# A change to a kernel

A Trainium2 kernel in raw Bass. Each change is traced through the code before it is run; then its result is given, and at the end why.

## The inputs

From the reference program:

~~~python
D_MODEL = 1024
BATCH = 1
SEQ = 256
DEPTH = 2
HEAD_DIM = 64
EPS = 1e-6
N_BRANCH = 3
CONV_WIDTH = D_MODEL
CONV_KERNEL = 31
RET_HEADS = 4
RET_QK_DIM = D_MODEL // RET_HEADS
RET_V_DIM = 2 * RET_QK_DIM
RET_CHUNK = 128
RET_THETA = 10000.0
ATTN_HEADS = D_MODEL // HEAD_DIM
ATTN_KV_HEADS = 4
ATTN_WINDOW = 128
ATTN_BLOCK = 128
ROPE_THETA = 500000.0
ROPE_DIM = HEAD_DIM // 4
IN_SPLITS = (
    2 * CONV_WIDTH,
    CONV_WIDTH,
    RET_HEADS * RET_QK_DIM,
    RET_HEADS * RET_QK_DIM,
    RET_HEADS * RET_V_DIM,
    RET_HEADS * RET_V_DIM,
    ATTN_HEADS * HEAD_DIM,
    ATTN_KV_HEADS * HEAD_DIM,
    ATTN_KV_HEADS * HEAD_DIM,
    ATTN_HEADS * HEAD_DIM,
    N_BRANCH * D_MODEL,
)
IN_WIDTH = sum(IN_SPLITS)
D_MIX = D_MODEL
N_Q_HEADS = 8
N_KV_HEADS = 2
GQA_GROUP = N_Q_HEADS // N_KV_HEADS
D_ATTN = N_Q_HEADS * HEAD_DIM
D_KV = N_KV_HEADS * HEAD_DIM
WINDOW = 128
ATT_BLOCK = 128
N_BUCKETS = 32
MAX_DISTANCE = 128
D_CONV = D_MIX // 4
CONV_WIDTH_2 = 3
def setup_inputs(seed=0):
    out = dict(first_inputs(seed))
    for name, value in second_inputs(seed + 1).items():
        if name != "x":
            out[name + "_2"] = value
    return out
def setup_inputs(seed=0):
    import zlib
    import numpy as np
    out = dict(_drawn_inputs(seed))
    spreads = {}
    factors = {'conv_b': 4.766,
     'conv_ln_g': 7.603,
     'conv_ln_b': 8.0,
     'q_norm_g': 8.0,
     'k_norm_g': 8.0,
     'attn_sink': 8.0,
     'norm1_g_2': 6.029,
     'norm2_g_2': 8.0,
     'q_norm_g_2': 8.0,
     'k_norm_g_2': 8.0,
     'attn_sink_2': 22.073,
     'sgu_b_2': 8.0,
     'out_norm_g_2': 6.944}
    for name, (base, spread) in spreads.items():
        noise = np.random.default_rng([zlib.crc32(name.encode()), seed]).standard_normal(out[name].shape)
        drawn = base * np.exp(spread * noise) if base else spread * noise
        out[name] = __import__('jax').numpy.asarray(drawn.astype(out[name].dtype))
    for name, factor in factors.items():
        out[name] = (out[name] * factor).astype(out[name].dtype)
    return out
~~~

## The kernel

This version passes the check below. Parts that the changes do not touch are left out, as marked.

~~~python
import numpy as np
from contextlib import ExitStack
import concourse.bass as bass
from concourse import mybir
F32 = mybir.dt.float32
F32R = mybir.dt.float32r
U32 = mybir.dt.uint32
ACT = mybir.ActivationFunctionType
ALU = mybir.AluOpType
AX = mybir.AxisListType
P = 128
DEPTH = 2
D = 1024
KT = D // P
T = 256
# ... lines 16 to 59 left out
        elif pair in (1, 4):
            wide("rq", RQ, pair // 3)
        elif pair in (2, 5):
# ... lines 63 to 130 left out
class Steps:
    def __init__(self, engine, sem):
        self.engine, self.sem, self.n = engine, sem, 0
# ... lines 134 to 137 left out
    def wait(self, n=None):
        self.engine.wait_ge(self.sem, self.n if n is None else n)
# ... lines 140 to 177 left out
def first_layer(nc, env, l, inp):
# ... lines 179 to 186 left out
    pb = arena(nc, env["base"], tag)
    n0, n1 = COFF["cosr"][0], COFF["iota"][0]
    CO, PA = env["const1"], env["par1"]
    pb.at[0] = env["base1"]
# ... lines 191 to 203 left out
    pb = arena(nc, env["ring_end"], tag)
# ... lines 205 to 234 left out
    with ExitStack() as cx:
        psA = cx.enter_context(nc.psum_tensor("f_psA" + tag, [P, 4, CH], F32))
# ... lines 237 to 242 left out
        S = {n: cx.enter_context(nc.semaphore("f_" + n + tag)) for n in names}
# ... lines 244 to 264 left out
        with nc.Block() as block:
            @block.sync
            def _(sp):
                for u in range(NRAW, U1 + NRAW):
                    if u == ADA_FROM - 4:
                        sp.wait_ge(G["c_out"], 16)
                        sp.dma_start(c_row[:, :], inp["c_row"]).then_inc(S["in_crow"], 16)
                    a = ada_tile(u + 1)
                    if a is not None:
# ... lines 274 to 277 left out
                        else:
                            sp.wait_ge(S["ada_done"], a - 1)
                        sp.dma_start(ada[a % 2], inp["ada"][l * HALF_MOD + a, :, :]).then_inc(S["in_ada"], 16)
                    if u == U1:
                        sp.wait_ge(S["ada_done"], HALF_MOD)
# ... lines 283 to 291 left out
                if l == 0:
                    sp.wait_ge(S["x_done"], 4)
# ... lines 294 to 468 left out
            def _(act):
                converted = env["heads"]
                def heads(upto):
                    while converted[0] <= g0 + min(upto, U1 + 1):
# ... lines 473 to 476 left out
                        nc.scalar.activation(w_hi[:, g % NW, :], raw[:, g % NRAW, :], ACT.Copy).then_inc(G["hi_ready"], 1)
# ... lines 478 to 483 left out
                def cast_heads(first, dst, banks):
                    for b in range(banks):
                        act.wait_ge(S["small_ready"], first + b + 1)
                        nc.scalar.activation(dst[:, 2 * b:2 * b + 2, :], psS[:, (first + b) % 4, :].rearrange("p (a n) -> p a n", a=2),
                                             ACT.Copy, scale=0.5).then_inc(S["act_hi"], 1)
                heads(0)
                act.wait_ge(G["in_pa"], 16 * (l + 1))
                for kt in range(KT):
                    act.wait_ge(S["small_ready"], small["norm"] + kt // 2 + 1)
                    nc.scalar.activation(h_hi[:, kt, :], psS[:, (small["norm"] + kt // 2) % 4, (kt % 2) * T:(kt % 2 + 1) * T],
                                         ACT.Copy, scale=par["norm_g"][:, kt:kt + 1]).then_inc(S["h_hi_ready"], 1)
                nc.scalar.activation(par["decay"], par["decay"], ACT.Exp).then_inc(S["decay_exp"], 1)
                asq = 0
                for s in steps:
# ... lines 498 to 524 left out
                    elif name == "out0":
                        act.wait_ge(S["m_sum"], j + 1)
                        act.wait_ge(G["unit_done"], done("g0", 3))
                        nc.scalar.activation(h_hi[:, 2 * j:2 * j + 2, :], mf[:, 2 * j:2 * j + 2, :], ACT.Copy, scale=0.5).then_inc(S["m_hi"], 1)
                    elif name == "final":
                        for t in range(NT):
                            act.wait_ge(S["x_done"], 2 * j + t + 1)
# ... lines 532 to 542 left out
                    elif name == "conv_gate":
                        act.wait_ge(S["conv_p"], 1)
                        act.wait_ge(G["unit_done"], done("out1b", 1))
                        nc.scalar.activation(a_hi[:, :, :], cy[:, :, :], ACT.Copy, scale=0.25).then_inc(S["act_hi"], 1)
                    elif name in ("tq", "tk"):
                        m = small[f"tq{j}" if name == "tq" else "tk"]
                        dst = qT if name == "tq" else kT
                        for b in range(2):
# ... lines 551 to 553 left out
                            nc.scalar.activation(dst[:, k:k + 2, :].rearrange("p a n -> p (a n)"), psS[:, (m + b) % 4, :], ACT.Copy).then_inc(S["small_read"], 1)
                    elif name == "rv":
                        act.wait_ge(G["unit_done"], g0 + s["u"] + s["nu"])
                        for t in range(NT):
                            act.wait_ge(S["acc_read"], n + t)
                            nc.scalar.activation(rv[:, j % 2, t, :], psA[:, (n + t) % 4, :], ACT.Copy).then_inc(S["acc_read"], 1)
# ... lines 560 to 573 left out
                    elif name == "attn_probs":
# ... lines 575 to 579 left out
                        for hh in range(2):
                            nc.scalar.activation(pt[:, hh, :], psS[:, 2 + hh, :], ACT.Copy).then_inc(S["pt_read"], 1)
# ... lines 582 to 615 left out
            def _(dve):
# ... lines 617 to 619 left out
                def modulation(u):
                    a = ada_tile(u)
                    if a is not None:
                        if a == 0:
                            dve.wait_ge(S["in_crow"], 16)
                        dve.wait_ge(S["in_ada"], 16 * (a + 1))
                        V.scalar_tensor_tensor(ada[a % 2], ada[a % 2], 1.0, c_row[:, :], ALU.mult, ALU.mult, accum_out=mod[:, l * HALF_MOD + a:l * HALF_MOD + a + 1]).then_inc(S["ada_done"], 1)
# ... lines 627 to 701 left out
                for s in steps:
# ... lines 703 to 712 left out
                    A = [psA[:, (n + t) % 4, :] for t in range(NT)]
                    if name == "glu_a":
                        dve.wait_ge(S["tanh_ready"], tanh_at[n - 1] + 1)
                        for f in range(2):
                            V.scalar_tensor_tensor(vpad[:, 2 * j + f, PADC:PADC + T], tmp[:, tanh_at[n - 1] % 4, f * T:(f + 1) * T], 1.0,
                                                   A[0][:, f * T:(f + 1) * T], ALU.add, ALU.mult).then_inc(S["acc_read"], 1)
                    elif name == "cgate":
                        dve.wait_ge(S["tanh_ready"], tanh_at[n] + 1)
                        V.scalar_tensor_tensor(cg[:, 2 * j:2 * j + 2, :].rearrange("p a n -> p (a n)"), tmp[:, tanh_at[n] % 4, :], 1.0,
                                               A[0], ALU.add, ALU.mult).then_inc(S["acc_read"], 1)
# ... lines 723 to 729 left out
                    elif name in ("aq", "akv"):
# ... lines 731 to 737 left out
                        for t in range(NT):
# ... lines 739 to 748 left out
                            V.tensor_tensor(x, A[t][:, 0:nh * 64].rearrange("p (h n) -> p h n", n=64), r, ALU.mult).then_inc(S["acc_read"], 1)
# ... lines 750 to 768 left out
                    elif name in ("out0", "out1a", "out1b", "out2"):
# ... lines 770 to 775 left out
                        if name == "out2":
                            V.scalar_tensor_tensor(m, g, 1.0, A[0], ALU.add, ALU.mult).then_inc(S["acc_read"], 1)
                        else:
                            w = part[:, j % 2, :]
                            V.scalar_tensor_tensor(w, g, 1.0, A[0], ALU.add, ALU.mult).then_inc(S["acc_read"], 1)
# ... lines 781 to 887 left out
                    elif name == "final":
                        dve.wait_ge(G["in_x"], 16 * (l + 2))
                        for t in range(NT):
# ... lines 891 to 895 left out
                            V.tensor_tensor(x, A[t], x, ALU.add).then_inc(S["x_done"], 1)
# ... lines 897 to 903 left out
def clear_sems(nc, S):
    nums = sorted(s.num for s in S.values())
    first = 0
    for i in range(1, len(nums) + 1):
        if i == len(nums) or nums[i] != nums[i - 1] + 1:
            nc.gpsimd.sem_clear(range(nums[first], nums[i - 1] + 1))
            first = i
def persistent(nc, env, cx, inp):
    pb = arena(nc, (nc.sbuf_base + 31) // 32 * 32)
# ... lines 913 to 976 left out
NE = 128
# ... lines 978 to 1032 left out
MODS = 48
# ... lines 1034 to 1036 left out
    pb = arena(nc, env["base1"])
# ... lines 1038 to 1050 left out
        S = {n: cx.enter_context(nc.semaphore("p_" + n)) for n in names}
# ... lines 1052 to 1100 left out
def second_mixer(nc, env, l, inp):
# ... lines 1102 to 1110 left out
    pb = arena(nc, env["base"], tag)
# ... lines 1112 to 1118 left out
    pb = arena(nc, env["peer_at"], tag)
# ... lines 1120 to 1132 left out
    pb = arena(nc, env["par2_at"] + 896, tag)
# ... lines 1134 to 1149 left out
    with ExitStack() as cx:
        psA = cx.enter_context(nc.psum_tensor("s_psA" + str(l), [P, 4, CH], F32))
# ... lines 1152 to 1157 left out
        S = {n: cx.enter_context(nc.semaphore("s_" + n + str(l))) for n in names}
# ... lines 1159 to 1165 left out
        with nc.Block() as block:
            @block.sync
            def _(sp):
# ... lines 1169 to 1178 left out
                for i in range(RING):
                    sp.dma_start(q_raw[:, i, :], inp["down"][l * ND + i, :, :]).then_inc(Q["raw" + str(i)], 16)
                sp.wait_ge(S["x_done"], 4)
                sp.dma_start(x_dram, Xr[:, :, :]).then_inc(G["x_out"], 16)
            @block.tensor
            def _(pe):
# ... lines 1185 to 1198 left out
                for s in steps:
# ... lines 1200 to 1202 left out
                    if kind in "BC":
# ... lines 1204 to 1206 left out
                        for f in range(2):
                            for kt in range(KT):
                                c = kt * 256
                                if kind == "B":
# ... lines 1211 to 1217 left out
                    elif kind == "A":
# ... lines 1219 to 1238 left out
                    elif kind == "H":
                        u, first = s["u"], name == "outb"
                        if first:
# ... lines 1242 to 1247 left out
                        for t in range(NT):
                            for k in range(4):
                                kt = 4 * first + k
                                for i, (x, w) in enumerate(fp32_pieces(a_hi, a_lo, wh, wl)):
                                    last = nc.tensor.matmul(psA[:, (n_out[j] + t) % 4, :], x[:, kt, t * P:(t + 1) * P], w[:, k * CH:(k + 1) * CH],
                                                            start=first and k == 0 and i == 0, stop=not first and k == 3 and i == 2)
                            if not first and j == 1 and t == 0:
# ... lines 1255 to 1321 left out
            def _(act):
                converted = env["heads"]
                def heads(upto):
                    while converted[0] <= g0 + min(upto, U2 - 1):
# ... lines 1326 to 1328 left out
                        nc.scalar.activation(w_hi[:, g % NW, :], raw[:, g % NRAW, :], ACT.Copy).then_inc(G["hi_ready"], 1)
# ... lines 1330 to 1336 left out
                for name, j in ACT2:
# ... lines 1338 to 1350 left out
                    elif name == "g1":
                        for b in range(2):
                            act.wait_ge(S["g1_ready"], b + 1)
                            nc.scalar.activation(g1[:, b * CH:(b + 1) * CH], psS[:, 2 + b, :], ACT.Copy).then_inc(S["g1_read"], 1)
# ... lines 1355 to 1366 left out
                    elif name == "probs":
# ... lines 1368 to 1370 left out
                        for hh in range(2):
                            nc.scalar.activation(pt[:, hh, :], psS[:, 2 + hh, 0:384], ACT.Copy).then_inc(S["pt_read"], 1)
# ... lines 1373 to 1382 left out
                    elif name == "conv_hi":
                        act.wait_ge(S["c_n"], 1)
                        for k in range(2):
                            nc.scalar.activation(a_hi[:, 4 + k, :], cy[:, k, :], ACT.Copy, scale=par["gain"][:, 4 + k:5 + k]).then_inc(S["a_hi_ready"], 1)
# ... lines 1387 to 1390 left out
                    elif name == "sgu_t":
                        act.wait_ge(S["small_ready"], small["ts"] + 1)
                        for kk in range(2):
                            nc.scalar.activation(a_hi[:, 6 + kk, :], psS[:, small["ts"] % 4, kk * T:(kk + 1) * T], ACT.Copy,
                                                 scale=par["gain"][:, 6 + kk:7 + kk]).then_inc(S["a_hi_ready"], 1)
                    elif name == "attn_t":
                        for i in range(2):
                            act.wait_ge(S["small_ready"], small["ta"] + i + 1)
                            for kk in range(2):
                                kt = 2 * i + kk
                                nc.scalar.activation(a_hi[:, kt, :], psS[:, (small["ta"] + i) % 4, kk * T:(kk + 1) * T], ACT.Copy,
                                                     scale=par["gain"][:, kt:kt + 1]).then_inc(S["a_hi_ready"], 1)
                    elif name == "out":
                        for t in range(NT):
                            act.wait_ge(S["x_done"], 2 * j + t + 1)
                            nc.scalar.activation(sq[:, 2 * j + t, :], Xr[:, t, j * CH:(j + 1) * CH], ACT.Square, scale=1.0 / 32,
                                                 accum_out=xss[:, 2 * j + t:2 * j + t + 1]).then_inc(G["x_sq"], 1)
                            if j == 1:
                                for i in ((1, 2), (0,))[t == 0]:
                                    act.wait_ge(Q["raw" + str(i)], 16)
                                    nc.scalar.activation(q_hi[:, i, :], q_raw[:, i, :], ACT.Copy).then_inc(Q["hi_ready"], 1)
# ... lines 1412 to 1434 left out
            def _(dve):
# ... lines 1436 to 1472 left out
                for name, j in DVE2:
# ... lines 1474 to 1482 left out
                    A = [psA[:, ((n_out[j] if name == "out" else n) + t) % 4, :] for t in range(NT)]
                    if name in ("q", "kvsu"):
# ... lines 1485 to 1491 left out
                        for t in range(NT):
# ... lines 1493 to 1496 left out
                            else:
                                kx = kd[:, t, :].rearrange("p (h c n) -> p h c n", c=2, n=64)
                                x = kx[:, :, 0, :]
                                own.step(V.tensor_copy(av[:, t, :], A[t][:, P:2 * P]))
                                own.step(V.tensor_copy(su[:, t, :], A[t][:, 256:512]))
                            dve.wait_ge(S["a_rstd"], i + 1)
                            r = ARS[:, at[i]:at[i] + nh].rearrange("p (h n) -> p h n", n=1).to_broadcast([P, nh, 64])
                            V.tensor_tensor(x, A[t][:, 0:nh * 64].rearrange("p (h n) -> p h n", n=64), r, ALU.mult).then_inc(S["acc_read"], 1)
# ... lines 1505 to 1511 left out
                    elif name == "sv":
                        x = A[0].rearrange("p (g n) -> p g n", n=64)
# ... lines 1514 to 1518 left out
                    elif name == "ch":
                        V.tensor_copy(ch[:, :, :].rearrange("p a n -> p (a n)"), A[0]).then_inc(S["acc_read"], 1)
# ... lines 1521 to 1523 left out
                    elif name == "cc":
                        dve.wait_ge(S["const_ready"], 2)
                        V.tensor_tensor(zp[:, :, 2:T + 2], A[0].rearrange("p (a n) -> p a n", a=2), ch[:, :, :], ALU.mult).then_inc(S["acc_read"], 1)
# ... lines 1527 to 1540 left out
                    elif name == "cb":
                        y = cy[:, :, :].rearrange("p a n -> p (a n)")
                        V.tensor_tensor(y, A[0], y, ALU.mult).then_inc(S["acc_read"], 1)
# ... lines 1544 to 1616 left out
                    elif name == "out":
                        for t in range(NT):
# ... lines 1619 to 1622 left out
                            V.tensor_tensor(w, A[t], g1[:, c], ALU.mult).then_inc(S["acc_read"], 1)
                            dve.wait_ge(S["acc_read"], n_out[j] + t + 1)
                            V.tensor_tensor(Xr[:, t, c], Xr[:, t, c], w, ALU.add).then_inc(S["x_done"], 1)
                first_rest(0)
                first_tile(nc, dve, env, diag[:, 0, :], S["tile_diag"])
                for i in range(1, RING):
                    first_rest(i)
        clear(nc, S)
# ... lines 1631 to 1651 stand in the diff
    norm_no = env["norm_no"] = env["norm_no"] + 1
    tag = str(l)
    more = l < DEPTH - 1
    Xr, ident, xss, RS, mod, GS2 = env["X"], env["ident"], env["xss"], env["rstd"], env["mods"][l], env["gain2"]
    SH2 = mod[:, 24:32]
# ... lines 1657 to 1663 stand in the diff
    hot_at = pb.at[0]
    hot1 = pb("e_hot1", [P, HOTS, GROUP, NE])
    hot2 = pb("e_hot2", [P, HOTS, GROUP, NE])
# ... lines 1667 to 1669 left out
    A = pb("e_a", [P, NE, T])
# ... lines 1671 to 1673 left out
    after = arena(nc, B_at + NT * D * 4, tag)
    c_row = after("e_crow", [P, D])
    ada = [after("e_ada0", [P, D]), after("e_ada1", [P, D])]
    gact = after("e_gact", [P, 2, T])
# ... lines 1678 to 1685 left out
    late = arena(nc, A_at + FIRST * T * 4, str(l))
    keys = late("e_keys", [P, 16, NE])
    qp = late("e_qp", [P, 2, 2, T])
    sc = late("e_sc", [P, 8, 4, NE])
    sc2 = late("e_sc2", [P, 4, NE])
# ... lines 1691 to 1702 left out
    assert late.at[0] <= A_at + NE * T * 4
    with ExitStack() as cx:
        psN = env["psN"]
# ... lines 1706 to 1712 stand in the diff
        psS = lambda i: ps[:, i % 2, :]
        psW = lambda g: ps[:, g % 4, :].rearrange("p (k n) -> p n k", k=GROUP)
        psY = lambda t, c: ps[:, 2 * t + c, :]
        def lo_wait(engine, i):
            if i < RING:
                engine.wait_ge(Q["lo_first"], i + 1)
            elif i < BY_POOL:
                engine.wait_ge(S["lo_pool"], i + 1 - RING)
            else:
                engine.wait_ge(S["lo_dve"], i + 1 - BY_POOL)
        with nc.Block() as block:
            @block.sync
            def _(sp):
                n1 = COFF["iota"][0]
                def load(i):
                    if i < ND:
                        src = inp["down"][l * ND + i, :, :]
                    else:
                        src = inp["up"][l * NE + (i - ND), :, :]
                    lo_wait(sp, i - RING)
                    sp.dma_start(raw[:, i % RING, :], src).then_inc(raw_in[i % RING], 16)
                sp.dma_start(keys[:, :, :].rearrange("p g t -> p (g t)"), inp["keys"][l, :, :]).then_inc(S["in_keys"], 16)
# ... lines 1735 to 1741 stand in the diff
                        sp.dma_start(Xr[:, :, :], x_dram).then_inc(G["in_x"], 16)
                    a = next_mod(i) if more else None
                    if a is not None:
                        if a >= 2:
                            sp.wait_ge(S["ada_done"], a - 1)
                        sp.dma_start(ada[a % 2][:, :], inp["ada"][MODS + a, :, :]).then_inc(S["in_ada"], 16)
                    load(i)
                    if more and i in NEXT_LOADS:
                        k = NEXT_LOADS.index(i)
                        if k == 0:
                            sp.wait_ge(S["g_lo_ready"], FREE)
                            sp.dma_start(env["par2"], inp["par2"][l + 1, :, :]).then_inc(G["in_pa"], 16)
                        env["load"](sp, DEPTH * U1 + U2 + k)
                if not more:
                    for n in range(4):
                        t, c = divmod(n, 2)
                        sp.wait_ge(S["x_done"], n + 1)
                        sp.dma_start(x_dram[:, t, c * CH:(c + 1) * CH], Xr[:, t, c * CH:(c + 1) * CH]).then_inc(S["out_x"], 16)
                    sp.wait_ge(S["out_x"], 64)
            @block.gpsimd
            def _(pool):
                for i in range(RING, BY_POOL):
                    pool.wait_ge(Q["hi_ready"], i + 1)
                    nc.gpsimd.tensor_tensor(lo[:, i % RING, :], raw[:, i % RING, :], hi[:, i % RING, :].bitcast(F32),
# ... lines 1766 to 1769 left out
            def _(pe):
                def down(n):
                    lo_wait(pe, n)
                    if n >= 4:
                        pe.wait_ge(S["psd_read"], n - 3)
                    r = n % RING
                    for kt in range(KT):
                        c = slice(kt * P, (kt + 1) * P)
                        if n == 0:
                            pe.wait_ge(S["h_lo_ready"], kt + 1)
                        for i, (w, h) in enumerate(fp32_pieces(hi[:, r, c], lo[:, r, c], h_hi[:, kt, :], h_lo[:, kt, :])):
                            last = nc.tensor.matmul(psD(n), w, h, start=kt == 0 and i == 0, stop=kt == KT - 1 and i == 2)
                    last.then_inc(S["unit_done"], 1)
                def scores(h):
                    pe.wait_ge(S["psd_read"], 2 * h + 2)
                    if h >= 2:
                        pe.wait_ge(S["sc_copied"], h - 1)
                    for t in range(NT):
                        for k in range(2):
                            last = nc.tensor.matmul(psS(h)[:, (2 * t + k) * NE:(2 * t + k + 1) * NE], qp[:, h % 2, k, t * P:(t + 1) * P],
                                                    keys[:, 2 * h + k, :], start=True, stop=True)
                    last.then_inc(S["score_mm"], 1)
                def gates(g):
                    pe.wait_ge(S["hot1_ready"], g + 1)
                    pe.wait_ge(S["hot2_ready"], g + 1)
                    pe.wait_ge(S["hot1_act"], g + 1)
                    if g >= 4:
                        pe.wait_ge(S["w_read_act"], g - 3)
                    for k in range(GROUP):
                        last = nc.tensor.matmul(ps[:, g % 4, k * NE:(k + 1) * NE], hot2[:, g % HOTS, k, :], hot1[:, g % HOTS, k, :],
                                                start=True, stop=True)
                    last.then_inc(S["w_mm"], 1)
                def up(x):
                    lo_wait(pe, ND + x)
                    pe.wait_ge(S["g_lo_ready"], x + 1)
                    b, r = x % 2, (ND + x) % RING
                    for t in range(NT):
                        tok = slice(t * P, (t + 1) * P)
                        for i, g, w in ((0, g_hi, hi), (1, g_hi, lo), (2, g_lo, hi)):
                            for c in range(2):
                                last = nc.tensor.matmul(psY(t, c), g[:, b, tok], w[:, r, c * CH:(c + 1) * CH],
                                                        start=x == 0 and i == 0, stop=x == NE - 1 and i == 2)
                        if x == NE - 1 and t == 0:
# ... lines 1813 to 1818 left out
                down(0)
                down(1)
                pe.wait_ge(S["in_keys"], 16)
                for h in range(1, 8):
                    down(2 * h)
                    down(2 * h + 1)
# ... lines 1825 to 1831 stand in the diff
                for i in range(3):
# ... lines 1833 to 1844 stand in the diff
                    last = nc.tensor.matmul(psN[:, c // 4, (c % 4) * P:(c % 4 + 1) * P], mod[:, 40 + c:41 + c].to_broadcast([P, P]), ident[:, :],
                                            start=True, stop=True)
                last.then_inc(S["gate_mm"], 1)
                pe.wait_ge(S["w_read_act"], GROUPS)
                for x in range(NE):
                    up(x)
                if more:
                    pe.wait_ge(S["tile_diag"], 1)
                    for b in range(4):
                        transpose_tile(nc, env, 0, b, diag[:, 0, :])
            @block.scalar
            def _(act):
                def head(i):
                    act.wait_ge(raw_in[i % RING], 16 * (i // RING + 1))
                    if i >= RING:
                        act.wait_ge(S["unit_done"], i - RING + 1)
                    nc.scalar.activation(hi[:, i % RING, :], raw[:, i % RING, :], ACT.Copy).then_inc(Q["hi_ready"], 1)
                def take(n):
                    act.wait_ge(S["unit_done"], n + 1)
                    x = n - PQ
                    if x < 0:
                        h, k = divmod(n, 2)
                        if h >= 2 and k == 0:
                            act.wait_ge(S["score_mm"], h - 1)
# ... lines 1869 to 1882 stand in the diff
                    act.wait_ge(S["score_mm"], h + 1)
                    nc.scalar.activation(sc[:, h, :, :].rearrange("p a n -> p (a n)"), psS(h), ACT.Copy).then_inc(S["sc_copied"], 1)
                def gated_last(g):
                    k = GROUP - 1
                    t = g * GROUP + k
                    if g >= HOTS:
                        act.wait_ge(S["w_mm"], g - HOTS + 1)
                    row = hot1[:, g % HOTS, k, :]
                    nc.scalar.activation(row, iota[:, :], ACT.Abs, bias=i1T[:, t:t + 1], scale=-1.0).then_inc(S["dist_ready"], 1)
# ... lines 1892 to 1908 stand in the diff
                    nc.scalar.activation(hv[:, kt, :], psN[:, kt // 2, (kt % 2) * T:(kt % 2 + 1) * T], ACT.Identity,
                                         scale=GS2[:, kt:kt + 1], bias=SH2[:, kt:kt + 1]).then_inc(S["hv_ready"], 1)
                for n in range(PQ + FIRST):
                    if n == PQ + FIRST - 4:
                        act.wait_ge(S["t_sub"], 1)
                        nc.scalar.activation(iv[:, 2, :, :], iv[:, 2, :, :], ACT.Exp).then_inc(S["t_exp"], 1)
                    take(n)
                    if 3 <= n <= PQ and (n % 2 or n == PQ):
                        scores_out(n // 2 - 1)
                    head(n + RING)
                act.wait_ge(S["picks_copied"], 3)
                nc.scalar.activation(ngT[:, :], gT[:, :].rearrange("p (g k) -> p g k", k=GROUP)[:, :, GROUP - 1], ACT.Copy, scale=-1.0).then_inc(S["neg_ready"], 1)
                act.wait_ge(S["neg_ready"], 1)
                gated_last(0)
                gated_last(1)
                for g in range(GROUPS):
# ... lines 1925 to 1938 stand in the diff
                        weighted_head(0)
                weighted_head(1)
                for x in range(NE):
                    if x + 2 < NE:
                        weighted_head(x + 2)
                    if x + RING < NE:
                        head(ND + x + RING)
                    if more and x in (NE - 10, NE - 8):
                        g = env["heads"][0]
                        act.wait_ge(env["raw_in"][g % env["NRAW"]], 16 * (g // env["NRAW"] + 1))
                        nc.scalar.activation(env["w_hi"][:, g % env["NW"], :], env["raw"][:, g % env["NRAW"], :], ACT.Copy).then_inc(G["hi_ready"], 1)
                        env["heads"][0] += 1
                    if x == FREE + 4:
                        act.wait_ge(S["gate_mm"], 1)
                        act.wait_ge(S["g_lo_ready"], FREE)
                        nc.scalar.activation(gate[:, :].rearrange("p (a n) -> p a n", a=2), psN[:, 0:2, :], ACT.Copy).then_inc(S["gate_ready"], 1)
                if more:
                    for n in range(4):
                        t, c = divmod(n, 2)
                        act.wait_ge(S["x_done"], n + 1)
# ... lines 1959 to 1961 left out
            def _(dve):
# ... lines 1963 to 1965 left out
                def choose(h):
# ... lines 1967 to 1979 left out
                    for t in range(NT):
                        first = tv[:, 0, t, h, :].rearrange("p (a c) -> p a c", c=1).to_broadcast([P, 16, 16])
                        second = tv[:, 1, t, h, :].rearrange("p (a c) -> p a c", a=1).to_broadcast([P, 16, 16])
                        own.step(V.tensor_tensor(cand[:, t, :].rearrange("p (a c) -> p a c", a=16), first, second, ALU.add))
# ... lines 1984 to 2012 left out
                def gated(g):
                    if g >= HOTS:
                        dve.wait_ge(S["w_mm"], g - HOTS + 1)
                    for k in range(GROUP - 1):
                        t = g * GROUP + k
                        ins = V.tensor_scalar(hot1[:, g % HOTS, k, :], iota[:, :], i1T[:, t:t + 1], gT[:, t:t + 1], ALU.is_equal, ALU.mult)
                    ins.then_inc(S["hot1_ready"], 1)
                    tokens = slice(g * GROUP, (g + 1) * GROUP)
                    V.tensor_tensor(hot2[:, g % HOTS, :, :], iota[:, :].rearrange("p (a n) -> p a n", a=1).to_broadcast([P, GROUP, NE]),
# ... lines 2022 to 2030 stand in the diff
                        V.tensor_tensor(lo[:, i % RING, :], raw[:, i % RING, :], hi[:, i % RING, :].bitcast(F32), ALU.subtract).then_inc(S["lo_dve"], 1)
                def modulation(i):
                    a = next_mod(i) if more else None
                    if a is not None:
                        if a == 0:
                            dve.wait_ge(S["in_crow"], 16)
                        dve.wait_ge(S["in_ada"], 16 * (a + 1))
                        V.scalar_tensor_tensor(ada[a % 2][:, :], ada[a % 2][:, :], 1.0, c_row[:, :], ALU.mult, ALU.mult,
                                               accum_out=env["mods"][l + 1][:, a:a + 1]).then_inc(S["ada_done"], 1)
# ... lines 2040 to 2046 stand in the diff
                dve.wait_ge(G["x_rstd"], NT * norm_no)
                V.tensor_scalar(diag[:, 1, :], ident[:, :], RS[:, 1:2], None, ALU.mult).then_inc(S["diag_ready"], 1)
                for kt in range(KT):
# ... lines 2050 to 2061 left out
                own.link(V.tensor_reduce(esum[:, :], e, AX.X, ALU.add))
                own.link(V.reciprocal(esum[:, :], esum[:, :]))
                V.tensor_tensor(e, e, esum[:, :].rearrange("p (a c) -> p a c", c=1).to_broadcast([P, 16, 16]), ALU.mult).then_inc(S["iv_ready"], 1)
                for i, dst in enumerate((i1T, i2T, gT)):
# ... lines 2066 to 2091 stand in the diff
                    if n == ND - 1:
                        weighted_rest(0)
                weighted_rest(1)
                for x in range(NE):
                    if x + 2 < NE:
                        weighted_rest(x + 2)
                    rest(ND + x + RING)
                    modulation(ND + x + 3)
# ... lines 2100 to 2106 left out
                dve.wait_ge(S["gate_ready"], 1)
                dve.wait_ge(S["half_done"], 1)
                dve.wait_ge(G["in_x"], 16 * (DEPTH + 2 + l))
                for n in range(5):
                    if n == 2:
                        dve.wait_ge(S["unit_done"], NU)
                    if n < 4:
                        t, c = divmod(n, 2)
                        cols = slice(c * CH, (c + 1) * CH)
                        V.tensor_tensor(prod[:, t, cols], psY(t, c), gate[:, cols], ALU.mult).then_inc(S["prod_done"], 1)
                    if n:
                        t, c = divmod(n - 1, 2)
                        cols = slice(c * CH, (c + 1) * CH)
                        dve.wait_ge(S["prod_done"], n)
                        V.tensor_tensor(Xr[:, t, cols], Xr[:, t, cols], prod[:, t, cols], ALU.add).then_inc(S["x_done"], 1)
# ... lines 2122 to 2125 left out
def program(nc, inp):
    env = dict(xd=inp["out"], bias_rows=inp["bias_rows"])
    with ExitStack() as cx:
# ... lines 2129 to 2132 left out
        for l in range(DEPTH):
            with ExitStack() as layer:
                names = "raw0 raw1 raw2 hi_ready lo_first".split()
# ... lines 2136 to 2139 left out
def unit_array(w, r0, c0, layout):
    tiles, cols = (4, 512) if layout == "A" else (8, 256)
# ... lines 2142 to 2181 left out
def second_arrays(c_2, rel_bias_2, w_ada_2, b_ada_2, norm1_g_2, norm2_g_2, w_in_2, q_norm_g_2, k_norm_g_2, attn_sink_2,
# ... lines 2183 to 2187 left out
    ada = np.empty((DEPTH * MODS, P, D), f)
    par = np.empty((DEPTH, P, P2N), f)
    for l in range(DEPTH):
        for u, (w, r0, c0, layout) in enumerate(SRC2):
            ws2[l * U2 + u] = unit_array(weights[w][l], r0, c0, layout)
        ada[l * MODS:(l + 1) * MODS] = w_ada_2[l].T.reshape(MODS, P, D)
# ... lines 2194 to 2207 left out
    return dict(c=np.tile(c_2[0], (P, 1)),
                rel=rel_bias_2, pick=pick, ada=ada, par2=par,
                sgw=np.ascontiguousarray(sgu_w_2.transpose(0, 3, 1, 2).reshape(DEPTH, P, 4 * P)),
                keys=np.ascontiguousarray(peer_sub_keys_2.transpose(0, 4, 1, 2, 3).reshape(DEPTH, P, 16 * NE)),
                down=np.concatenate([peer_wq_2.reshape(DEPTH, KT, P, PQ, P).transpose(0, 3, 2, 1, 4).reshape(DEPTH, PQ, P, D),
                                     peer_down_2.reshape(DEPTH, NE, NE, KT, P).transpose(0, 1, 4, 3, 2).reshape(DEPTH, NE, P, D)],
                                    axis=1).reshape(DEPTH * ND, P, D),
                up=peer_up_2.reshape(DEPTH * NE, NE, D)), ws2
# ... lines 2216 to 2237 left out
~~~

## The check

Each version is built for the chip and then run in the instruction-level simulator with its race detector on. The run must end, and the outputs must be finite and agree with the reference within bounds. A version can fail by a data race, a semaphore race, a deadlock, NaN or inf, wrong values, a read of memory that it has not written, or a refusal by the build. The simulator fills memory that was never written with NaN and refuses most reads of bytes that still belong to an earlier tile.

## Change 1, to the kernel above

~~~diff
--- before.py
+++ after.py
@@ -1631,21 +1631,24 @@
 PQ = 16
 ND = PQ + NE
 NU = ND + NE
-FIRST = 56
-STAGED = 11
+FIRST = 45
+SLOTS = 11
 GROUP = 4
 GROUPS = T // GROUP
 HOTS = 3
 RING = 3
 BY_POOL = PQ + FIRST + RING
-def staged_after(g):
-    n = (g + 1) * STAGED // GROUPS
-    return PQ + FIRST + n - 1 if n > g * STAGED // GROUPS else None
-ADA_UNIT = PQ + FIRST + STAGED + 8
+INSIDE = GROUPS
+def gelu_tiles(g):
+    return FIRST + max(0, g - 1)
+def gates_before(j):
+    return min(T, GROUP * (j + 2))
+ADA_UNIT = PQ + FIRST + INSIDE + 5
+ADA_SPAN = PQ + 2 * NE - 4 - ADA_UNIT
 def next_mod(i):
     k = i - ADA_UNIT
-    a = k * MODS // 176
-    return a if 0 <= a < MODS and (k == 0 or (k - 1) * MODS // 176 < a) else None
+    a = k * MODS // ADA_SPAN
+    return a if 0 <= a < MODS and (k == 0 or (k - 1) * MODS // ADA_SPAN < a) else None
 NEXT_LOADS = [ND + 84 + 9 * k for k in range(4)]
 def peer(nc, env, l, inp):
     x_dram, G, Q = env["xd"], env["G"], env["Q"]
@@ -1657,7 +1660,7 @@
     h_hi, h_lo = env["h_hi"], env["h_lo"]
     pb = arena(nc, env["X_at"], tag)
     B_at = pb.at[0]
-    B = pb("e_b", [P, STAGED, T])
+    B = pb("e_b", [P, SLOTS, T])
     i1T, i2T, gT = (pb("e_" + n, [P, T]) for n in ("i1T", "i2T", "gT"))
     ngT = pb("e_ngT", [P, GROUPS])
     iota = pb("e_iota", [P, P])
@@ -1706,7 +1709,7 @@
         ps = cx.enter_context(nc.psum_tensor("e_ps" + str(l), [P, 4, CH], F32))
         names = """in_const in_keys diag_ready half_done tile_diag hv_ready h_lo_ready norm_mm lo_pool lo_dve unit_done psd_read score_mm sc_copied
             dve_step t_sub t_exp iv_ready picks_mm picks_copied hot1_ready hot2_ready hot1_act dist_ready neg_ready w_mm w_read_dve w_read_act
-            staged_mult weighted g_hi_ready g_lo_ready gate_mm gate_ready prod_done x_done out_x in_crow in_ada ada_done""".split()
+            weighted g_hi_ready g_lo_ready gate_mm gate_ready prod_done x_done out_x in_crow in_ada ada_done""".split()
         S = {n: cx.enter_context(nc.semaphore("e_" + n + str(l))) for n in names}
         raw_in = [Q["raw0"], Q["raw1"], Q["raw2"]]
         psD = lambda n: psN[:, n % 4, 0:T]
@@ -1735,7 +1738,7 @@
                 sp.dma_start(iota[:, :], inp["consts"][:, n1:n1 + P]).then_inc(S["in_const"], 16)
                 for i in range(RING, NU):
                     if i == ADA_UNIT:
-                        sp.wait_ge(S["staged_mult"], 1)
+                        sp.wait_ge(S["weighted"], INSIDE)
                         if more:
                             sp.dma_start(c_row[:, :], inp["c_row"]).then_inc(S["in_crow"], 16)
                     if i == ADA_UNIT + 4:
@@ -1825,7 +1828,7 @@
                     scores(h - 1)
                 down(PQ)
                 scores(7)
-                for n in range(PQ + 1, PQ + FIRST):
+                for n in range(PQ + 1, PQ + FIRST - 1):
                     down(n)
                 pe.wait_ge(S["sc_copied"], 8)
                 pe.wait_ge(S["iv_ready"], 1)
@@ -1833,12 +1836,11 @@
                     for t in range(NT):
                         last = nc.tensor.transpose(ps[:, i, t * P:(t + 1) * P], iv[:, i, t, :], ident[:, :])
                     last.then_inc(S["picks_mm"], 1)
+                down(PQ + FIRST - 1)
                 for g in range(GROUPS):
                     gates(g)
-                    n = staged_after(g)
-                    if n is not None:
-                        down(n)
-                for n in range(PQ + FIRST + STAGED, ND):
+                    down(PQ + FIRST + g)
+                for n in range(PQ + FIRST + INSIDE, ND):
                     down(n)
                 pe.wait_ge(S["psd_read"], ND)
                 for c in range(KT):
@@ -1869,14 +1871,20 @@
                         ins = nc.scalar.activation(qp[:, h % 2, k, :], psD(n), ACT.Copy)
                     elif x < FIRST:
                         ins = nc.scalar.activation(A[:, x, :], psD(n), ACT.Gelu)
-                    elif x < FIRST + STAGED:
-                        if x == FIRST:
+                    elif x < FIRST + INSIDE:
+                        j = x - FIRST
+                        ready = gates_before(j)
+                        if j == 0:
                             act.wait_ge(G["x_out"], 16 * (l + 2))
-                        ins = nc.scalar.activation(B[:, x - FIRST, :], psD(n), ACT.Gelu)
+                        if j >= SLOTS:
+                            act.wait_ge(S["weighted"], j - SLOTS + 1)
+                        ins = nc.scalar.activation(B[:, j % SLOTS, 0:ready], psD(n)[:, 0:ready], ACT.Gelu)
+                        if ready < T:
+                            ins = nc.scalar.activation(A[:, x, ready:T], psD(n)[:, ready:T], ACT.Gelu)
                     else:
-                        w = x - FIRST - STAGED
+                        w = x - FIRST - INSIDE
                         if w >= 2:
-                            act.wait_ge(S["weighted"], w - 1)
+                            act.wait_ge(S["weighted"], INSIDE + w - 1)
                         ins = nc.scalar.activation(gact[:, w % 2, :], psD(n), ACT.Gelu)
                     ins.then_inc(S["psd_read"], 1)
                 def scores_out(h):
@@ -1892,17 +1900,16 @@
                     act.wait_ge(S["dist_ready"], g + 1)
                     nc.scalar.activation(row, row, ACT.Relu, bias=gT[:, t:t + 1], scale=ngT[:, g:g + 1]).then_inc(S["hot1_act"], 1)
                 def to_a(g):
+                    x = gelu_tiles(g)
                     act.wait_ge(S["w_read_dve"], g + 1)
-                    nc.scalar.activation(A[:, FIRST:NE, g * GROUP:(g + 1) * GROUP], psW(g)[:, FIRST:NE, :], ACT.Copy).then_inc(S["w_read_act"], 1)
+                    nc.scalar.activation(A[:, x:NE, g * GROUP:(g + 1) * GROUP], psW(g)[:, x:NE, :], ACT.Copy).then_inc(S["w_read_act"], 1)
                 def weighted_head(x):
                     if x >= 2:
                         act.wait_ge(S["unit_done"], ND + x - 1)
-                    if x < FIRST:
+                    if x < FIRST + INSIDE:
                         act.wait_ge(S["w_read_dve"], GROUPS)
-                    elif x < FIRST + STAGED:
-                        act.wait_ge(S["staged_mult"], 1)
-                    else:
-                        act.wait_ge(S["weighted"], x - FIRST - STAGED + 1)
+                    if x >= FIRST:
+                        act.wait_ge(S["weighted"], x - FIRST + 1)
                     nc.scalar.activation(g_hi[:, x % 2, :], A[:, x, :], ACT.Copy).then_inc(S["g_hi_ready"], 1)
                 for kt in range(KT):
                     act.wait_ge(S["norm_mm"], kt // 2 + 1)
@@ -1925,14 +1932,11 @@
                     if g + 2 < GROUPS:
                         gated_last(g + 2)
                     to_a(g)
-                    n = staged_after(g - 1) if g else None
-                    if n is not None:
+                    if g:
+                        n = PQ + FIRST + g - 1
                         take(n)
                         head(n + RING)
-                n = staged_after(GROUPS - 1)
-                take(n)
-                head(n + RING)
-                for n in range(PQ + FIRST + STAGED, ND):
+                for n in range(PQ + FIRST + INSIDE - 1, ND):
                     take(n)
                     head(n + RING)
                     if n == ND - 2:
@@ -2022,9 +2026,16 @@
                                     i2T[:, tokens].rearrange("p (a n) -> p a n", n=1).to_broadcast([P, GROUP, NE]),
                                     ALU.is_equal).then_inc(S["hot2_ready"], 1)
                 def into_a(g):
+                    x = gelu_tiles(g)
                     dve.wait_ge(S["w_mm"], g + 1)
-                    a = A[:, 0:FIRST, g * GROUP:(g + 1) * GROUP]
-                    V.tensor_tensor(a, psW(g)[:, 0:FIRST, :], a, ALU.mult).then_inc(S["w_read_dve"], 1)
+                    dve.wait_ge(S["psd_read"], PQ + x)
+                    a = A[:, 0:x, g * GROUP:(g + 1) * GROUP]
+                    V.tensor_tensor(a, psW(g)[:, 0:x, :], a, ALU.mult).then_inc(S["w_read_dve"], 1)
+                def gate_early(j):
+                    x, ready = FIRST + j, gates_before(j)
+                    dve.wait_ge(S["psd_read"], PQ + x + 1)
+                    a = A[:, x, 0:ready]
+                    V.tensor_tensor(a, a, B[:, j % SLOTS, 0:ready], ALU.mult).then_inc(S["weighted"], 1)
                 def rest(i):
                     if BY_POOL <= i < NU:
                         dve.wait_ge(Q["hi_ready"], i + 1)
@@ -2040,7 +2051,7 @@
                 def weigh(n):
                     x = n - PQ
                     dve.wait_ge(S["psd_read"], n + 1)
-                    V.tensor_tensor(A[:, x, :], A[:, x, :], gact[:, (x - FIRST - STAGED) % 2, :], ALU.mult).then_inc(S["weighted"], 1)
+                    V.tensor_tensor(A[:, x, :], A[:, x, :], gact[:, (x - FIRST - INSIDE) % 2, :], ALU.mult).then_inc(S["weighted"], 1)
                 def weighted_rest(x):
                     dve.wait_ge(S["g_hi_ready"], x + 1)
                     V.tensor_tensor(g_lo[:, x % 2, :], A[:, x, :], g_hi[:, x % 2, :].bitcast(F32), ALU.subtract).then_inc(S["g_lo_ready"], 1)
@@ -2066,26 +2077,15 @@
                     dve.wait_ge(S["picks_mm"], i + 1)
                     V.tensor_copy(dst[:, :], ps[:, i, 0:T]).then_inc(S["picks_copied"], 1)
                 dve.wait_ge(S["picks_copied"], 3)
-                dve.wait_ge(S["psd_read"], PQ + FIRST)
-                for g in range(GROUPS):
-                    gated(g)
-                    if g >= 2:
+                for g in range(GROUPS + 3):
+                    if g < GROUPS:
+                        gated(g)
+                    if 2 <= g < GROUPS + 2:
                         into_a(g - 2)
-                    n = staged_after(g - 4) if g >= 4 else None
-                    if n is not None:
-                        rest(n + RING)
-                into_a(GROUPS - 2)
-                into_a(GROUPS - 1)
-                for g in range(GROUPS - 4, GROUPS):
-                    n = staged_after(g)
-                    if n is not None:
-                        rest(n + RING)
-                dve.wait_ge(S["w_read_act"], GROUPS)
-                first = PQ + FIRST + STAGED
-                dve.wait_ge(S["psd_read"], first)
-                a = A[:, FIRST:FIRST + STAGED, :]
-                V.tensor_tensor(a, a, B[:, :, :], ALU.mult).then_inc(S["staged_mult"], 1)
-                for n in range(first, ND):
+                    if g >= 3:
+                        gate_early(g - 3)
+                        rest(PQ + FIRST + g - 3 + RING)
+                for n in range(PQ + FIRST + INSIDE, ND):
                     weigh(n)
                     rest(n + RING)
                     modulation(n + 3)
~~~

### Trace

1. Hunks in order.
   - Constants: FIRST 56→45. STAGED becomes SLOTS=11. INSIDE=64. `gelu_tiles`, `gates_before`, ADA_UNIT=130, ADA_SPAN=138 and BY_POOL=64 follow.
   - B keeps 11 slots. The semaphore `staged_mult` goes.
   - sync: the wait before `c_row` becomes `weighted` ≥ 64.
   - PE: `down(60)` moves behind the picks transposes, and one down follows each gates group.
   - ACT `take`: 64 tiles are split between B slots and A columns. `to_a` gets a new bound and `weighted_head` new bounds and waits, and the loop takes one tile per group.
   - DVE: `into_a` has a growing tile range. `gate_early` is new, `weigh` is re-indexed, the loop runs GROUPS+3 trips, and the waits on `w_read_act` and `psd_read` and the bulk multiply go.

2. Column bookkeeping. Tile 45+j has ready = min(256, 4(j+2)).
   - `to_a(g)` copies raw gates into tiles from 45+max(0,g-1), so tile 45+j gets groups 0..j+1, which are columns 0..4(j+2)-1.
   - `into_a(g)` multiplies tiles below that bound, so tile 45+j gets groups from j+2.
   - j=0: `to_a` writes columns 0..7, ACT stores Gelu in A columns 8..255, and B holds 0..7. j=30: the split is at column 128. j=62 and 63: ready=256, all in B, and the `if ready < T` branch is skipped.
   - `to_a(63)` starts at tile 107 (j=62), which matches. Tiles 109..127 get every group raw and go to `weigh`. Each column is multiplied once.

3. Is `gate_early(j)` ordered after the raw gates arrive? It waits `psd_read` ≥ 62+j. That increment comes from `take(61+j)`, which ACT issues in trip g=j+1 after `to_a(j+1)` for j up to 62; for j=63, `take(124)` follows `to_a(63)`. The Trainium skill's PSUM page calls the ScalarE queue strict FIFO, and the same increment sits on the second of the two activations, so B is covered by it. The kernel's `gated` likewise puts one increment on the last of several instructions. The removed `w_read_act` wait is replaced this way: `weigh(125)` waits `psd_read` ≥ 126, issued after `to_a(63)`.

4. Does `into_a(g)` see the Gelu values it multiplies? It waits `psd_read` ≥ 16+x, where x is `gelu_tiles(g)`: 61 for g=0 and 1, 62 for g=2, 123 for g=63. That covers tiles below x. The A columns it writes are disjoint from `to_a(g)` (tiles ≥ x) and from `gate_early` (columns below ready).

5. Early-trip deadlock test.
   - `take(60)` needs `down(60)`, behind `iv_ready` and the transposes. `iv_ready` needs `t_exp`, issued at n=57 before `take(57)`. PE has downs up to 59 beforehand, and unit 60's low half is Pool's (below 64). Closed.
   - ACT g=0: `to_a(0)` needs DVE trip 2, which needs w_mm 1 and psd_read 61, both present.
   - ACT g=1: `to_a(1)` needs DVE trip 3 with w_mm 2, so `gates(1)` behind `down(61)`. `down(61)` needs psd_read 58 and Pool's unit 61. `take(61)` and `head(64)` follow. DVE trip 3 then passes `gate_early(0)` at 62 and `rest(64)` at hi_ready 65.

6. General trip g.
   - ACT enters with psd_read 60+g. `to_a(g)` needs `into_a(g)`, which waits exactly 60+g (g ≥ 1) and w_mm g+1.
   - `gates(g)` stands behind `down(60+g)`, needing psd_read 57+g and the low half of 60+g. DVE made that in trip g-1 (for g up to 3 it is Pool's), and its head was issued in ACT trip g-2.
   - The DVE trip before, g+1, needs `gate_early(g-2)` at 60+g, and `rest(62+g)` from the head of ACT trip g-1.
   - At g=30: 90 needed and 90 present. The margin is zero, but the cycle does not close.

7. The tail. ACT g=63 takes 123 and issues head 126. DVE trip 65 does `into_a(63)` (123), `gate_early(62)` (124) and `rest(126)`. ACT's later range starts at 124: `take(124)` raises psd_read to 125 and is followed by head 127. DVE trip 66 does `gate_early(63)` (125) and `rest(127)`. Then n=125 starts `weigh` with w=0. Heads and rests are contiguous: 64..127, 128..146, then 147 on.

8. B slot reuse. At j=11 ACT waits `weighted` ≥ 1, so `gate_early(0)` has read slot 0. At j=63 it waits 53, covering j=52, which is slot 8, as 63%11=8. Only DVE increments `weighted`, in order. `take` for w=2 waits 65, which is `weigh(125)`, so gact slot 0 is free.

9. Aliases.
   - B lies at X_at. Its first write waits `x_out`, as before, now at unit 61.
   - Split writes reach A tiles ≥ 45, where keys, qp, sc and iv lay. ACT passed `picks_copied` ≥ 3 first, and tiles written earlier by `take` stay below 45.
   - `late` starts 11264 bytes earlier, so its end assertion gains room.
   - gact overlaps hot1/hot2 bytes. `take(125)` follows `to_a(63)`, whose w_read_dve 64 implies w_mm 64, so PE has finished with them.

10. Sync. At i=130 it waits `weighted` 64, reached with loads up to 126 only, and loads up to 129 are already issued. That count also ends B reads, i1T/gT/iota reads on DVE, and ACT's `gated_last(63)`. So `c_row`, the ada tiles and the Xr reload at 134 are ordered. First modulation: DVE n=127, after `rest(130)`, whose raw load follows the ada load. Sync at a=2 (i=136) waits `ada_done` 1, produced at n=127. The last index is a=47 at k=136, i=266, below 272.

11. `weighted_head(x)`: x<109 waits w_read_dve 64, and x≥45 waits `weighted` x-44. For x=108 that is 64 (`gate_early(63)`), and for x=109 it is 65 (`weigh(125)`). DVE `weighted_rest` follows through `g_hi_ready`, so its same-engine read is covered.

12. PSUM. `psD(n)` is read twice by ACT before psd_read rises, and `down(n+4)` waits for n+1. In `ps`, DVE reads bank g%4 first, ACT after w_read_dve, and PE reuses it after w_read_act g-3. New operands are fp32 slices on DVE and ACT, with one PSUM input each. No bank is shared at once.

13. Space: B has the same shape and one semaphore goes. Whether left-out lines use other positions cannot be read, but no printed name dangles.

14. Weighing. No fault was found. The riskiest new access is `gate_early` reading A[x, 0:ready] and B, closed by `dve.wait_ge(S["psd_read"], PQ + x + 1)`. The tightest coupling is `into_a` against `take`, where the counts meet exactly and always forward. The forecast is a pass.

Verdict before the run: it passes the check (chance of passing: 87 in 100).

### Result

The version passed the check. It also gave the right result on a Trainium2 chip.

## Why change 1 passed

A near version failed with a data race:

~~~text
PsumBankConflict: PSUM bank conflict (core 0): DVE READ(e_ps0) and the earlier Activation READ(e_ps0) both use PSUM bank 4, partitions 0-31, and nothing orders them: the earlier instruction is Activation instruction #719 and engine DVE is only synchronized with Activation instructions through #714.
Prior Instruction I-20208 : ACT Activation wait:S[e_w_mm0]>=1 out=[dt.float32@e_a0_12841_set+11520:[[32768, 128], [256, 83], [1, 4]]] in=[dt.float32@e_ps0_set+45:[[2048, 128], [1, 83], [128, 4]], 0, 1, 0] func=ActivationFunctionType.Copy  update:S[e_w_read_act0]++1
[cut]
~~~

From that version to this one:

~~~diff
--- before.py
+++ after.py
@@ -1799,5 +1799,4 @@
                     if g >= 4:
                         pe.wait_ge(S["w_read_act"], g - 3)
-                        pe.wait_ge(S["w_read_dve"], g - 3)
                     for k in range(GROUP):
                         last = nc.tensor.matmul(ps[:, g % 4, k * NE:(k + 1) * NE], hot2[:, g % HOTS, k, :], hot1[:, g % HOTS, k, :],
@@ -1850,5 +1849,4 @@
                 last.then_inc(S["gate_mm"], 1)
                 pe.wait_ge(S["w_read_act"], GROUPS)
-                pe.wait_ge(S["w_read_dve"], GROUPS)
                 for x in range(NE):
                     up(x)
@@ -1904,5 +1902,5 @@
                 def to_a(g):
                     x = gelu_tiles(g)
-                    act.wait_ge(S["w_mm"], g + 1)
+                    act.wait_ge(S["w_read_dve"], g + 1)
                     nc.scalar.activation(A[:, x:NE, g * GROUP:(g + 1) * GROUP], psW(g)[:, x:NE, :], ACT.Copy).then_inc(S["w_read_act"], 1)
                 def weighted_head(x):
~~~

The easiest place to break is PSUM `ps`. For group g, DVE's `into_a(g)` and ACT's `to_a(g)` read the same bank, `psW(g)`, over different tiles. Disjoint tiles do not help: the message applies the rule by bank and partitions, and the Trainium skill's PSUM page counts two engines reading one bank and quadrant at once as a collision.

`act.wait_ge(S["w_read_dve"], g + 1)` puts ACT's read after DVE's. PE's wait on `w_read_act` then implies that both readers are done.

The near version had `act.wait_ge(S["w_mm"], g + 1)` there. That is `wait:S[e_w_mm0]>=1` in the message, for g=0, with input `e_ps0_set+45` and 83 tiles (128 − 45). DVE was synchronized with Activation only through #714, not #719. The DVE instruction is not printed; it is likely `into_a(0)`, reading tiles 0 to 44 of that bank.

The other risk, the moving split between B and A, closes by count. Tile 45+j gets raw gates for groups 0 to j+1 and in-place multiplies from group j+2. `gate_early(j)` waits `psd_read` ≥ 62+j, which ACT posts after `to_a(j+1)` for j up to 62; for j=63, `take(124)` follows `to_a(63)`. The version also ran right on the chip; the near version's chip result is not run.

The trace in hindsight. The forecast was right. Steps 2 to 4 and 6 decide the split and the cycle; step 12 names the bank order that the near version lost.

Step 6 is false in "whose head was issued in ACT trip g-2": trip t takes 60+t and heads 63+t, so the head of unit 60+g comes in trip g-3. The cycle stays open with more slack.

Step 12 is false in "with one PSUM input each": `gate_early` reads A and B, both in SBUF, so none.

The other counts hold when recomputed. Step 13 left hidden positions open; the pass settles that doubt for the check.

To carry over. When two engines read different tiles of one PSUM bank and a change moves the boundary between them, check that a semaphore orders the two reads and that PE's reuse wait covers both.
